# Layered token mixer with decayed attention heads and routed experts

A Trainium2 kernel in Tile, and a series of changes to it. Each change is traced through the code, then its result is given.

The kernel runs `depth` layers. Each layer draws its projection weights through `take`, which keeps three pieces ready; each piece is split into a high and a low float32r part and multiplied with the three matmuls of `mm3`. Other work, such as the modulation vectors of `ada_steps`, the attention parts `scores`, `values` and `back`, and the routing, is placed between pieces by `tick`, `defer` and `background`. A loop over 32 experts then gathers tokens into slots, applies the expert matrices and adds the weighted results onto `res`, and `tc.For_i(0, nov, 1)` treats the overflow blocks. Tiles come from rotating pools (30 slots in `u4`, seven each in `a4` and `t2`, eight PSUM banks), and `manual_schedule` keeps PE and SP in written order throughout.

## The inputs

The reference program's inputs, by name, type and shape:

~~~text
x: float32 [1, 256, 1024]
c: float32 [1, 1024]
ctx: float32 [1, 256, 1024]
c_ctx: float32 [1024]
w_ada: float32 [2, 1024, 6144]
b_ada: float32 [2, 6144]
g_mix: float32 [2, 1024]
g_ffn: float32 [2, 1024]
w_in: float32 [2, 1024, 7168]
w_s: float32 [2, 8, 128, 128]
b_s: float32 [2, 8, 128]
g_sgu: float32 [2, 1024]
decay_logit: float32 [2, 2, 4]
w_pa: float32 [2, 1024, 1024]
w_pb: float32 [2, 1024, 1024]
w_out: float32 [2, 1024, 1024]
w_group: float32 [2, 1024, 4]
b_group: float32 [2, 4]
w_erouter: float32 [2, 1024, 32]
b_erouter: float32 [2, 32]
w1: float32 [2, 32, 1024, 512]
w3: float32 [2, 32, 1024, 512]
w2: float32 [2, 32, 512, 1024]
g_final: float32 [1024]
~~~

## The kernel

This version passes the check below. Parts that the changes do not touch are left out, as marked.

~~~python
import math
from contextlib import ExitStack
import numpy as np
import concourse.bass as bass
import concourse.tile as tile
from concourse import mybir
from concourse.masks import make_identity
from concourse._compat import with_exitstack
F32 = mybir.dt.float32
F32R = mybir.dt.float32r
BF16 = mybir.dt.bfloat16
I32 = mybir.dt.int32
U32 = mybir.dt.uint32
AF = mybir.ActivationFunctionType
ALU = mybir.AluOpType
PSUM = bass.MemoryType.PSUM
DRAM = bass.MemoryType.DRAM
P = 128
D = 1024
KD = D // P
NX = 256
NTOK = 512
HEADS = 4
DK = 128
DV = 256
GRID_W = 64
EXPERTS = 32
GROUPS = 4
PER_GROUP = 8
FF = 512
CAP = 64
NBLK = EXPERTS + 16
EPS = 1e-6
U0, VA0, Q0, K0, V0, GR0, GA0, GB0 = 0, 1024, 2048, 2560, 3072, 4096, 5120, 6144
LOW = -3.0e38
PRE = (({29: 1, 52: 1, 55: 1, 57: 1, 60: 1, 62: 2, 64: 1, 68: 2, 76: 1}, 5, 9),
       ({4: 1, 8: 2, 12: 1, 18: 1, 33: 1, 38: 1, 47: 1, 50: 2, 58: 1, 59: 1, 60: 1, 61: 1, 63: 1, 65: 1, 73: 1, 74: 1, 75: 1}, 2, 12))
VA_FIRST = [(0, 0), (0, 1), (1, 0), (1, 1), (1, 2), (1, 3), (0, 2), (0, 3)]
RING = (25, 35)
KEPT = [dict(zip((*range(a, a + 5), *range(b, b + 4)), ("raw", "raw", "raw") + 3 * ("whi", "wlo"))) for a, b in ((12, 19), (24, 29))]
KEPT[1].update({8: "a4", 9: "a4", 10: "a4"})
AHEAD = (4, 3)
@with_exitstack
def hybrid_kernel(
    ctx: ExitStack,
# ... lines 46 to 49 left out
):
    nc = tc.nc
    depth = w_in.shape[0]
    V, S, G, T = nc.vector, nc.scalar, nc.gpsimd, nc.tensor
    const = ctx.enter_context(tc.tile_pool(name="const", bufs=1))
    u4 = ctx.enter_context(tc.tile_pool(name="u4", bufs=30))
    wp = ctx.enter_context(tc.tile_pool(name="wp", bufs=3))
    a4 = ctx.enter_context(tc.tile_pool(name="a4", bufs=7))
    t2 = ctx.enter_context(tc.tile_pool(name="t2", bufs=7))
    sm = ctx.enter_context(tc.tile_pool(name="sm", bufs=1))
    ps = ctx.enter_context(tc.tile_pool(name="ps", bufs=8, space=PSUM))
    dr = ctx.enter_context(tc.tile_pool(name="dr", bufs=1, space=DRAM))
    ctx.enter_context(tc.manual_schedule(engines={mybir.EngineType.PE, mybir.EngineType.SP}))
    cnt = [0]
    def nm(s):
        cnt[0] += 1
        return f"{s}_{cnt[0]}"
    def bank():
        return ps.tile([P, 512], F32, tag="mm", name=nm("mm"))
    def t2t(shape=(P, 512), dt=F32):
        return t2.tile(list(shape), dt, tag="t2", name=nm("t2"))
    def a4t(shape=(P, D), dt=F32):
        return a4.tile(list(shape), dt, tag="a4", name=nm("a4"))
    def u4t(shape=(P, D), dt=F32):
        return u4.tile(list(shape), dt, tag="u4", name=nm("u4"))
    def small(shape, dt=F32, tag=None, bufs=2):
        return sm.tile(list(shape), dt, tag=tag, name=nm(tag), bufs=bufs)
    def after(inst, gate):
        if gate is not None:
            tc.add_manual_dep(inst.ins, gate.ins.name,
                              mybir.DependencyInfo(mybir.DependencyClass.Sync, mybir.DependencyReason.DATA), reason="gate")
# ... lines 81 to 94 left out
    ident = const.tile([P, P], F32, name="ident")
    make_identity(nc, ident)
    iota = const.tile([P, P], F32, name="iota")
# ... lines 98 to 100 left out
    upper = const.tile([P, P], BF16, name="upper")
    V.tensor_scalar(out=upper, in0=after_p, scalar1=0.0, scalar2=None, op0=ALU.is_gt)
    ones_bf = const.tile([P, P], BF16, name="ones_bf")
    V.memset(ones_bf, 1.0)
    ones32 = const.tile([P, 32], F32, name="ones32")
    V.memset(ones32, 1.0)
    mhalf = const.tile([P, 8], F32, name="mhalf")
    V.memset(mhalf, -0.5)
    first_silu = small([P, 8], tag="first_silu", bufs=1)
    ada_d = [dr.tile([2, 6 * D], F32, name=f"ada{l}") for l in range(depth)]
    dec = const.tile([P, 16], F32, name="dec")
# ... lines 112 to 115 left out
    cst = const.tile([P, KD, 2], F32, name="cst")
    cst32 = u4t((P, KD, 32))
    V.memset(cst32, 0.0)
    gcol = const.tile([P, 4, KD], F32, name="gcol")
# ... lines 120 to 131 left out
    lg = const.tile([P, depth, 2, HEADS], F32, name="lg")
    lgf = lg.rearrange("p l d h -> p (l d h)")
    lgs = const.tile([P, 3, depth, HEADS], F32, name="lgs")
    def log_decay():
# ... lines 136 to 153 left out
        V.tensor_scalar(out=lgs[:, 2], in0=lg[:, :, 1], scalar1=float(NX), scalar2=None, op0=ALU.mult)
    def rsqrt(dst, src):
        n = src.shape[-1]
        G.tensor_tensor(out=dst, in0=src, in1=mhalf[:, 0:n], op=ALU.pow)
    def rms_of(ss):
        V.tensor_scalar(out=ss, in0=ss, scalar1=1.0 / D, scalar2=EPS, op0=ALU.mult, op1=ALU.add)
        rs = small([P, 1], tag="rs", bufs=4)
        rsqrt(rs, ss)
        return rs
    def rms_scale(xt):
        junk = t2t((P, D), BF16)
        ss = small([P, 1], tag="ss", bufs=4)
        S.activation(junk, xt, AF.Square, accum_out=ss)
        return rms_of(ss)
    low_by = [V]
    def split_w(raw, shape=(P, 4, 256), view=None):
        hi = wp.tile(list(shape), F32R, tag="whi", name=nm("whi"))
        lo = wp.tile(list(shape), F32R, tag="wlo", name=nm("wlo"))
        rv = raw if view is None else view
        S.activation(hi, rv, AF.Copy)
        low_by[0].tensor_tensor(out=lo, in0=rv, in1=hi.bitcast(F32), op=ALU.subtract)
        return hi, lo
    between = ExitStack()
    background = []
    deferred = []
    ticks = [0]
    def tick():
        ticks[0] += 1
        while deferred and deferred[0][0] <= ticks[0]:
            deferred.pop(0)[1]()
        if background and ticks[0] % (2 if layer[0] else 8):
            background.pop(0)()
    def defer(n, fn):
        deferred.append((ticks[0] + n, fn))
        deferred.sort(key=lambda d: d[0])
    def flush():
        while deferred:
            deferred.pop(0)[1]()
    def keep_busy(n):
        o = bank()
        for _ in range(n):
            T.matmul(o[:, 0:P], lhsT=ident, rhs=iota, start=True, stop=True)
    later = []
    def piece(src, c0, kh):
        raw = wp.tile([P, 4, 256], F32, tag="raw", name=nm("raw"))
        nc.sync.dma_start(raw, src[kh * 512:(kh + 1) * 512, c0:c0 + 256].rearrange("(k p) n -> p k n", p=P))
        return (lambda: split_w(raw)) if later else split_w(raw)
    def piece_wide(src, c0, q):
        raw = wp.tile([P, 2, 512], F32, tag="raw", name=nm("raw"))
        nc.sync.dma_start(raw, src[q * 256:(q + 1) * 256, c0:c0 + 512].rearrange("(k p) n -> p k n", p=P))
        return (lambda: split_w(raw, (P, 2, 512))) if later else split_w(raw, (P, 2, 512))
    def piece_vg(l, h, q):
        raw = wp.tile([P, 2, 2, DV], F32, tag="raw", name=nm("raw"))
        for i, c0 in enumerate((V0, GR0)):
            nc.sync.dma_start(raw[:, :, i], w_in[l, q * 256:(q + 1) * 256, c0 + h * DV:c0 + (h + 1) * DV].rearrange("(k p) n -> p k n", p=P))
        return split_w(raw.rearrange("p k i n -> p k (i n)"), (P, 2, 512))
    def piece_qk(l, h, kh):
        raw = wp.tile([P, 4, 2, P], F32, tag="raw", name=nm("raw"))
# ... lines 212 to 214 left out
        return (hi.rearrange("p (k i) e f -> p k (i e f)", i=2), lo.rearrange("p (k i) e f -> p k (i e f)", i=2))
    def mm3(out, sh, sl, mh, ml, first, last):
        T.matmul(out, lhsT=sh, rhs=mh, start=first, stop=False)
        T.matmul(out, lhsT=sh, rhs=ml, start=False, stop=False)
        return T.matmul(out, lhsT=sl, rhs=mh, start=False, stop=last)
    coming, ready, taken, layer, units = [], [], [0], [0], []
    def pump(n):
        l = layer[0]
        for _ in range(n):
# ... lines 224 to 232 left out
            elif tag and tag != "a4" and j < EXPERTS * 12 - 12:
                tl = wp.tile([P, 2, 512], F32, tag=tag, name=nm(tag))
# ... lines 235 to 243 left out
    def fill(n):
        while len(ready) < n and coming:
            ready.append(coming.pop(0)())
    def take():
        fill(3)
        taken[0] += 1
        pump(PRE[layer[0]][0].get(taken[0] - 1, 0))
        return ready.pop(0)
    def feat_major(jobs):
# ... lines 253 to 261 left out
        return os_, i
    def tok_half(jobs, os_, kh):
        wt = take()
        for o, (act, t0) in zip(os_, jobs):
# ... lines 266 to 268 left out
        return i
    def tok_quarter(jobs, os_, q, first, last, between=None):
        wt = take()
        for o, (act, t0, n) in zip(os_, jobs):
# ... lines 273 to 278 left out
    def tok_wide(jobs):
        os_ = [bank() for _ in jobs]
        for q in range(4):
            i = tok_quarter(jobs, os_, q, q == 0, q == 3)
            tick()
        return os_, i
    def tok_major(jobs):
        os_ = [bank()[:, 0:256] for _ in jobs]
        for kh in range(2):
            i = tok_half(jobs, os_, kh)
            tick()
        return os_, i
    def split_act(dst_hi, dst_lo, src, eng=None):
        S.activation(dst_hi, src, AF.Copy)
        (eng or G).tensor_tensor(out=dst_lo, in0=src, in1=dst_hi.bitcast(F32), op=ALU.subtract)
    def ada_bias(l, v):
        b = t2t((P, 256))
        G.memset(b, 0.0)
        nc.sync.dma_start(b[0:P:32, :], b_ada[l, v * D:(v + 1) * D].rearrange("(j n) -> j n", j=4))
        return b
    raws, nexts = [], []
    def ada_raw(l, v, k, alloc=u4t):
        raw = alloc((P, 4, 256))
        nc.sync.dma_start(raw, w_ada[l, k * P:(k + 1) * P, v * D:(v + 1) * D].rearrange("p (j n) -> p j n", j=4))
        return raw
    HALF = D // 2
# ... lines 305 to 313 left out
        def load():
            k = len(units_)
            raw = u4t((P, 2, HALF))
            nc.sync.dma_start(raw, w_ada[0, k * P:(k + 1) * P, 0:2 * D].rearrange("p (v n) -> p v n", v=2)[:, :, c * HALF:(c + 1) * HALF])
            units_.append(raw)
        def step(k):
            for v in range(2):
                for j in range(2):
                    g = 32 * (2 * v + j)
                    T.matmul(o[g:g + 32, 0:256], lhsT=cst32[:, k, :], rhs=units_[k][:, v, j * 256:(j + 1) * 256], start=(k == 0),
                             stop=(k == KD - 1), tile_position=(0, g))
# ... lines 325 to 339 left out
        return load, step, finish
    def ada_steps(l, v):
        streams = 1 if l == depth - 1 and v > 1 else 2
        acc = []
        def step(k):
            raw = raws.pop(0)
            for _ in range(min(len(nexts), (2 if not layer[0] and ticks[0] > 24 else 1) - len(raws))):
                raws.append(ada_raw(*nexts.pop(0), u4t if ticks[0] < 30 else a4t))
            for i in range(streams):
                if k == 0:
                    acc.append((u4t if ticks[0] < 24 else a4t)((P, 4, 256)))
                if k == 0 and i:
                    S.activation(acc[i], raw, AF.Copy, scale=cst[:, k, i:i + 1])
                elif k == 0:
                    V.tensor_scalar(out=acc[i], in0=raw, scalar1=cst[:, k, i:i + 1], scalar2=None, op0=ALU.mult)
                else:
                    V.scalar_tensor_tensor(out=acc[i], in0=raw, scalar=cst[:, k, i:i + 1], in1=acc[i], op0=ALU.mult, op1=ALU.add)
            if k == KD - 1:
                b = ada_bias(l, v)
                defer(2 if ticks[0] < 24 else 1, lambda: finish(b))
        def finish(b):
            o = bank()
            for i in range(streams):
                for j in range(4):
                    T.matmul(o[32 * j:32 * j + 32, i * 256:(i + 1) * 256], lhsT=ones32, rhs=acc[i][:, j], start=True, stop=True,
                             tile_position=(0, 32 * j))
            r = t2t((P, 2, 256))
            rv = r[:, 0:streams]
            V.tensor_tensor(out=rv, in0=o[:, 0:streams * 256].rearrange("p (i n) -> p i n", i=streams),
                            in1=b[:, None, :].to_broadcast([P, streams, 256]), op=ALU.add)
            if v < 2 or v == 3:
                defer(1, lambda: columns(r))
            if v == 4:
                g = t2t((P, 256))
                G.memset(g, 0.0)
                nc.sync.dma_start(g[0:P:32, :], g_ffn[l].rearrange("(j n) -> j n", j=4))
                V.scalar_tensor_tensor(out=rv, in0=rv, scalar=1.0, in1=g[:, None, :].to_broadcast([P, streams, 256]), op0=ALU.add, op1=ALU.mult)
            if v > 1:
                for i in range(streams):
                    G.dma_start(ada_d[l][i, v * D:(v + 1) * D].rearrange("(j n) -> j n", j=4), r[0:P:32, i])
        def columns(r):
            o2 = bank()
            for i in range(streams):
                for c_ in range(2):
                    T.transpose(o2[:, (2 * i + c_) * P:(2 * i + c_ + 1) * P], r[:, i, c_ * P:(c_ + 1) * P], ident)
            ada_cols(l, min(v, 2), lambda i: o2[:, 2 * i * P:2 * (i + 1) * P].rearrange("p (b j i) -> p b j i", b=2, j=4)[:, :, :, 0])
            if v == 3 and l == 0:
                defer(1, lambda: router_const(l))
        return [lambda k=k: step(k) for k in range(KD)]
    mods = [const.tile([P, 2, 3, KD], F32, name=f"mod{l}") for l in range(depth)]
    def ada_cols(l, v, col):
        for i in range(1 if l == depth - 1 and v > 1 else 2):
            V.tensor_copy(mods[l][:, i, v].rearrange("p (j b) -> p j b", j=4), col(i).rearrange("p b j -> p j b"))
            if v == 1:
                V.scalar_tensor_tensor(out=mods[l][:, i, 1], in0=mods[l][:, i, 1], scalar=1.0, in1=gcol[:, l],
                                       op0=ALU.add, op1=ALU.mult)
    def ada_planned(vectors):
        for l, v in vectors:
            background.extend(ada_steps(l, v))
            nexts.extend((l, v, k) for k in range(KD))
    ada_planned([(0, v) for v in range(2, 6)] + [(1, v) for v in range(4)])
    rc = const.tile([P, 2, 36], F32, name="rc")
    def router_const(l):
        for i in range(1 if l == depth - 1 else 2):
            o = bank()
            for k in range(KD):
                T.matmul(o[:, 0:36], lhsT=mods[l][:, i, 2, k:k + 1].to_broadcast([P, P]), rhs=wr[:, k], start=(k == 0), stop=(k == KD - 1))
            V.tensor_tensor(out=rc[:, i], in0=o[:, 0:36], in1=rc[:, i], op=ALU.add)
    wr = const.tile([P, KD, 36], F32, name="wr")
    def load_small():
        nc.sync.dma_start(dec, decay.rearrange("l d h -> (l d h)").partition_broadcast(P))
    def load_router(l):
        nc.sync.dma_start(wr[:, :, 32:36], w_group[l].rearrange("(k p) n -> p k n", p=P))
        nc.sync.dma_start(wr[:, :, 0:32], w_erouter[l].rearrange("(k p) n -> p k n", p=P))
        for i in range(2):
            nc.sync.dma_start(rc[:, i, 32:36], b_group[l].partition_broadcast(P))
            nc.sync.dma_start(rc[:, i, 0:32], b_erouter[l].partition_broadcast(P))
    def row_everywhere(tl):
        for hh in range(2):
            o = bank()
            T.matmul(o, lhsT=ones32[0:1, 0:1].to_broadcast([1, P]), rhs=tl[0:1, hh * 512:(hh + 1) * 512], start=True, stop=True)
            S.activation(tl[:, hh * 512:(hh + 1) * 512], o, AF.Copy)
    def load_gating(l):
        wsT = a4t((P, 8, P))
        wsr = a4t((P, 8, P))
        bsb = a4t((P, 8, P))
        nc.sync.dma_start(wsr, w_s[l].rearrange("g p q -> p g q"))
        nc.sync.dma_start(bsb, b_s[l].rearrange("g p -> (g p)").partition_broadcast(P).rearrange("q (g p) -> q g p", g=8))
        def turn():
            for hh in range(2):
                o = bank()
                for g in range(4):
                    T.transpose(o[:, g * P:(g + 1) * P], wsr[:, hh * 4 + g], ident)
                V.tensor_copy(wsT[:, hh * 4:hh * 4 + 4], o.rearrange("p (g q) -> p g q", g=4))
        return wsT, bsb, turn
    ms = {}
    def mod_slices(l, pc, gate=None):
        r = []
        for i in range(1 if l == depth - 1 else 2):
            tl = t2t((P, 2, 256))
            after(nc.sync.dma_start(tl, ada_d[l][i].rearrange("(v n) -> v n", v=6)[2:5:2, pc * 256:(pc + 1) * 256].partition_broadcast(P)), gate)
            r.append(tl)
        return r
    def out_piece(l, pc, kh):
        r = piece(w_out[l], pc * 256, kh)
        if kh and pc == 3:
            ms[l, pc] = mod_slices(l, pc)
        return r
    def out_wide(l, q):
        r = piece_wide(w_out[l], 0, q)
        if q > 1:
            ms[l, q - 2] = mod_slices(l, q - 2)
        return r
    def plan(l):
        for g, q in (VA_FIRST if l == 0 else [(g, q) for g in range(2) for q in range(4)]):
            coming.append(lambda g=g, q=q: piece_wide(w_in[l], VA0 + g * 512, q))
        for kh, src, cols in ([(kh, w_in, U0 + pc * 256) for pc in range(4) for kh in range(2)]
                              + [(kh, w, c0 + pc * 256) for pc in range(4) for w, c0 in ((w_in, GA0), (w_pa, 0)) for kh in range(2)]):
            coming.append(lambda kh=kh, src=src, cols=cols: piece(src[l], cols, kh))
        for h in range(HEADS):
            coming.extend([lambda kh=kh, h=h: piece_qk(l, h, kh) for kh in range(2)])
            coming.extend([lambda q=q, h=h: piece_vg(l, h, q) for q in range(4)])
        coming.extend([lambda kh=kh, c=c: piece(w_in[l], GB0 + c * 256, kh) for c in range(4) for kh in range(2)])
        coming.extend([lambda kh=kh, c=c: piece(w_pb[l], c * 256, kh) for c in range(4) for kh in range(2)])
        coming.extend([lambda q=q: out_wide(l, q) for q in range(4)])
        coming.extend([lambda kh=kh, c=c: out_piece(l, c, kh) for c in range(2, 4) for kh in range(2)])
    plan(0)
    for l in range(depth):
# ... lines 468 to 474 left out
        def normed(ts):
# ... lines 476 to 481 left out
            return r
        def turned_in(xx):
            xi = [u4t((P, 4, NX)) for _ in range(2)]
            for tt in range(2):
# ... lines 486 to 495 left out
        def modulated(i, xi, hi, lo_, k):
            h = xi[k // 4][:, k % 4]
            S.activation(hi, h, AF.Identity, scale=mod[:, i, 1, k:k + 1], bias=mod[:, i, 0, k:k + 1])
            V.tensor_scalar(out=h, in0=h, scalar1=mod[:, i, 1, k:k + 1], scalar2=mod[:, i, 0, k:k + 1], op0=ALU.mult, op1=ALU.add)
            (G if k % 4 == 3 else V).tensor_tensor(out=lo_, in0=h, in1=hi.bitcast(F32), op=ALU.subtract)
        def turned_bank(xx, o, kp, tt):
            for k in range(2):
                T.transpose(o[:, k * NX + tt * P:k * NX + (tt + 1) * P], xx[tt][:, (2 * kp + k) * P:(2 * kp + k + 1) * P], ident)
        def modulated_bank(i, o, tl, dst, kp, ways):
            for step in range(3):
                for k, w in ((2 * kp, ways[0]), (2 * kp + 1, ways[1])):
# ... lines 507 to 518 left out
        if not last:
# ... lines 520 to 531 left out
            for k in range(KD):
                hk = u4t((P, 2, NTOK), F32R)
                hx.append((hk[:, 0], hk[:, 1]))
            def mod_half(i, kh):
                for k in range(kh * 4, kh * 4 + 4):
                    modulated(i, xi[i], *(a[:, i * NX:(i + 1) * NX] for a in hx[k]), k)
# ... lines 538 to 576 left out
        else:
# ... lines 578 to 598 left out
            def ctx_part(kp):
                if kp % 2 == 0:
                    xc.append(u4t((P, 4, NX)))
                o = bank()
                for tt in range(2):
                    turned_bank(xc, o, kp, tt)
                modulated_bank(1, o, xc[-1], hc, kp, ("SSG", "VSG"))
            for kp in range(KD // 2):
                defer(8 + kp, lambda kp=kp: ctx_part(kp))
            defer(13, between.close)
            defer(14, lambda: load_router(1))
            def ada_rest():
                ada_planned([(1, 4), (1, 5)])
                raws.append(ada_raw(*nexts.pop(0), a4t))
            defer(15, ada_rest)
            defer(20, lambda: router_const(1))
        fj = [(f, hx, 0, nq) for f in range(2)]
        tj = [(hx, t * P) for t in range(nt)]
        tw = [(hx, t * P, 512) for t in range(nt)]
        vgj = tw + [(hc, t * P, DV) for t in range(2)] if last else tw
        qkj = fj + [(1, hc, 0, NX)] if last else fj
        def expert_weights(e):
            u = units[12 * e:12 * e + 12]
            return [lambda k: u[k // 2 * 2][:, k % 2], lambda k: u[k // 2 * 2 + 1][:, k % 2], lambda s: u[8 + s]]
# ... lines 623 to 702 left out
        for h in range(HEADS):
# ... lines 704 to 731 left out
            scs = []
            def scores(qk=qk, scs=scs, dself=dself, dcross=dcross):
                for s in range(ns):
                    keys = ((0, dself), (2, dcross)) if s == 0 else ((2, dself),)
# ... lines 736 to 746 left out
            def values(scs=scs, yb=yb, vh=vh, vl=vl, gr=gr):
# ... lines 748 to 750 left out
                for s in range(ns):
                    kts = range(4) if s == 0 else range(2)
                    o = bank()
                    for tt in range(2):
                        for kt in kts:
                            sh, sl = (scs[2 * s + kt // 2][:, part, kt % 2, tt * P:(tt + 1) * P] for part in range(2))
                            vk = kt if s == 0 else 2 + kt
                            mm3(o[:, tt * DV:(tt + 1) * DV], sh, sl, vh[:, vk], vl[:, vk], kt == 0, kt == kts[-1])
                    for tt in range(2):
                        V.bn_stats(st[:, 2 * s + tt], o[:, tt * DV:(tt + 1) * DV])
                        V.bn_aggr(mv[:, 2 * s + tt], st[:, 2 * s + tt])
                    V.tensor_scalar(out=rs[:, 2 * s:2 * s + 2], in0=mv[:, 2 * s:2 * s + 2, 1], scalar1=EPS, scalar2=None, op0=ALU.add)
                    rsqrt(rs[:, 2 * s:2 * s + 2], rs[:, 2 * s:2 * s + 2])
                    for tt in range(2):
                        t = 2 * s + tt
                        V.tensor_scalar(out=yb[:, t], in0=o[:, tt * DV:(tt + 1) * DV], scalar1=mv[:, t, 0:1], scalar2=rs[:, t:t + 1],
                                        op0=ALU.subtract, op1=ALU.mult)
                        G.tensor_tensor(out=yb[:, t], in0=yb[:, t], in1=gr[:, t], op=ALU.mult)
            def back(h=h, yb=yb):
                for f in range(2):
                    o = bank()
                    for t in range(nt):
                        T.transpose(o[:, t * P:(t + 1) * P], yb[:, t, f * P:(f + 1) * P], ident)
                    split_act(yT[2 * h + f][0], yT[2 * h + f][1], o[:, 0:nq], V)
            defer(1 if h or last else 2, scores)
            os_, _ = tok_wide(vgj)
            for t in range(4):
                split_act(vh[:, t], vl[:, t], os_[t][:, 0:DV], V)
            for t in range(nt):
                S.activation(gr[:, t], os_[t][:, DV:2 * DV], AF.Silu)
            defer(1, values)
            defer(3, back)
        sgb = []
        for pc in range(4):
# ... lines 785 to 810 left out
        X = mybir.AxisListType.X
# ... lines 812 to 828 left out
        ssq = small([P, 4, 4], tag="ssq", bufs=1)
        def residual(pc, ts, os_, ms):
            cs = slice(pc * 256, (pc + 1) * 256)
            for t, o in zip(ts, os_):
                V.tensor_tensor(out=o, in0=o, in1=ms[t // 2][:, 0], op=ALU.mult)
            for t, o in zip(ts, os_):
                done = V.tensor_tensor(out=res[t][:, cs], in0=res[t][:, cs], in1=o, op=ALU.add)
            for t, o in zip(ts, os_):
                (G if pc < 3 else V).tensor_tensor(out=h2[t][:, cs], in0=res[t][:, cs], in1=ms[t // 2][:, 1], op=ALU.mult)
            for t, o in zip(ts, os_):
                S.activation(o, res[t][:, cs], AF.Square, accum_out=ssq[:, t, pc:pc + 1])
            return done
        def turned(pc, ts):
            o = bank()
            for j, t in enumerate(ts):
                for f in range(2):
                    T.transpose(o[:, (2 * j + f) * P:(2 * j + f + 1) * P], h2[t][:, pc * 256 + f * P:pc * 256 + (f + 1) * P], ident)
            r = t2t()
            n = 2 * len(ts) * P
            S.activation(r[:, 0:n], o[:, 0:n], AF.Copy)
            return r
        def logits(pc, ts, r, o):
            for j, t in enumerate(ts):
                for f in range(2):
                    T.matmul(o[:, t * 36:(t + 1) * 36], lhsT=r[:, (2 * j + f) * P:(2 * j + f + 1) * P], rhs=wr[:, 2 * pc + f],
                             start=(f == 0), stop=(f == 1))
        def route_piece(pc):
            rs_ = [turned(pc, (2 * i, 2 * i + 1)) for i in range(ns)]
            def rest():
                o = bank()
                for i in range(ns):
                    logits(pc, (2 * i, 2 * i + 1), rs_[i], o)
                ov, lv = o[:, 0:nt * 36], lr[:, 0:nt].rearrange("p t e -> p (t e)")
                if pc == 0:
                    V.tensor_copy(lv, ov)
                else:
                    V.tensor_tensor(out=lv, in0=lv, in1=ov, op=ALU.add)
            return rest
        os_, _ = tok_wide([(mT[t // 2], t % 2 * P, 512) for t in range(nt)])
        for pc in range(2):
            done = residual(pc, range(nt), [o[:, pc * 256:(pc + 1) * 256] for o in os_], ms[l, pc])
            if pc == 0:
                ms[l, 2] = mod_slices(l, 2, done)
        waiting = []
        defer(1, lambda: waiting.append(route_piece(0)))
        defer(2, lambda: waiting.pop(0)())
        defer(3, lambda: waiting.append(route_piece(1)))
        os_, _ = tok_major([(mT[t // 2], t % 2 * P) for t in range(nt)])
        residual(2, range(nt), os_, ms[l, 2])
        wts = [take() for _ in range(2)]
        sh2 = []
        for i in range(ns):
            tl = u4t()
            nc.sync.dma_start(tl, ada_d[l][i, 3 * D:4 * D].partition_broadcast(P))
            sh2.append(tl)
        pump(PRE[l][1])
        def out_tile(t, amid=None):
# ... lines 886 to 894 left out
        def final(t):
            V.tensor_reduce(out=rs4[:, t:t + 1], in_=ssq[:, t], axis=X, op=ALU.add)
            V.tensor_scalar(out=rs4[:, t:t + 1], in0=rs4[:, t:t + 1], scalar1=1.0 / D, scalar2=EPS, op0=ALU.mult, op1=ALU.add)
            rsqrt(rs4[:, t:t + 1], rs4[:, t:t + 1])
        def scaled(t):
            S.activation(h2[t], h2[t], AF.Copy, scale=rs4[:, t:t + 1])
            G.tensor_tensor(out=h2[t], in0=h2[t], in1=sh2[t // 2], op=ALU.add)
        def first_part(t):
            h2h[t] = u4t((P, D), F32R)
            S.activation(h2h[t], h2[t], AF.Copy)
        def second_part(t, eng):
            h2l[t] = u4t((P, D), F32R)
            eng.tensor_tensor(out=h2l[t], in0=h2[t], in1=h2h[t].bitcast(F32), op=ALU.subtract)
        def scaled_at_once(t):
            V.scalar_tensor_tensor(out=h2[t], in0=h2[t], scalar=rs4[:, t:t + 1], in1=sh2[t // 2], op0=ALU.mult, op1=ALU.add)
# ... lines 910 to 913 left out
        def last_turned(t):
            tr[t] = turned(3, (t,))
            final(t)
        def last_logits(t):
            logits(3, (t,), tr[t], lob)
        for op in ("o0 r o1 R t0 o2 l0 t1 s0 O3 l2 t3 s1 l3" if nt == 4 else "o0 r t0 o1 R l0 t1 l1").split():
            t = int(op[1]) if op[1:] else None
            if op == "r":
                waiting.pop(0)()
                rest = route_piece(2)
            elif op == "R":
# ... lines 925 to 971 left out
        W = 2 * nt
# ... lines 973 to 993 left out
        def slots(e0, n, pm, src, ts):
            V.tensor_tensor(out=pm[:, ts, 0:n * CAP].rearrange("p t (e s) -> p t e s", e=n),
                            in0=iota[:, None, None, 1:CAP + 1].to_broadcast([P, ts.stop - ts.start, n, CAP]),
                            in1=src[:, ts, e0:e0 + n, None].to_broadcast([P, ts.stop - ts.start, n, CAP]), op=ALU.is_equal)
# ... lines 998 to 1020 left out
        def place(base, n, dst):
            for t in range(nt):
                V.tensor_scalar(out=dst[:, t, 0:n], in0=iota[:, 0:n], scalar1=base[:, 2 * t:2 * t + 1], scalar2=None, op0=ALU.is_equal)
                V.scalar_tensor_tensor(out=dst[:, t, 0:n], in0=iota[:, 0:n], scalar=base[:, 2 * t + 1:2 * t + 2], in1=dst[:, t, 0:n].bitcast(F32),
                                       op0=ALU.is_equal, op1=ALU.add)
        def dispatch_some(pm, n, xg, hh, o=None, ks=range(4)):
            o = o or bank()
            for k in ks:
# ... lines 1029 to 1041 left out
        def gathered(o, n):
            y = t2t()
            V.tensor_copy(y[0:n], o[0:n])
            return y
        def spread(y, n, xg, hh):
            o = bank()
            for k in range(4):
                T.transpose(o[:, k * n:(k + 1) * n], y[0:n].rearrange("n (a p j) -> n a j p", p=P, j=2)[:, k // 2, k % 2], ident[0:n, 0:n])
            S.activation(xg[:, hh * 4:hh * 4 + 4, 0:n], o[:, 0:4 * n].rearrange("p (k n) -> p k n", k=4), AF.Copy)
        def dispatch(pm, n, xg, hh):
            if split:
                spread(gathered(gather(pm, n, hh), n), n, xg, hh)
            else:
                dispatch_some(pm, n, xg, hh)
        def places(base, n):
            pm = t2t((P, 4, P), F32R)
            place(base, n, pm)
            return pm
        def quad_places(q):
            pm = a4t((P, 4, 256), F32R)
            slots(4 * q, 4, pm, where, slice(0, nt))
            return pm
        def quad_tiles():
            return [a4t((P, 4, 256)) for _ in range(2)]
        def quad_block(pm, xq, k, held):
# ... lines 1067 to 1074 left out
            if k % 2:
                S.activation(xq[k // 4][:, k % 4 - 1:k % 4 + 1], o.rearrange("p (k n) -> p k n", k=2), AF.Copy)
        def pair_places(pr):
            pm = t2t((P, 4, P), F32R)
            slots(2 * pr, 2, pm, where, slice(0, nt))
            return pm
        def combine_parts(pm, n, w, pt=None):
            o = bank()
            for t in range(nt):
# ... lines 1084 to 1094 left out
            return pt, sw
        def expert(xg, s0, wa, wb, wc, mid=None, after_in=None, after_turn=None, banks=1):
            o = bank()
            for k in range(KD):
                if mid and k in mid:
                    mid[k]()
                x = xg[k // 4][:, k % 4] if type(xg) is list else xg[:, k]
                for h, w in ((0, wb), (1, wa)):
                    T.matmul(o[h * 64:(h + 1) * 64, :], lhsT=x[:, s0:s0 + 64], rhs=w(k), start=(k == 0), stop=(k == KD - 1),
                             tile_position=(0, 64 * h))
            hh = t2t()
            S.activation(hh[0:64], o[64:128, :], AF.Silu)
            V.tensor_tensor(out=hh[0:64], in0=o[0:64, :], in1=hh[0:64], op=ALU.mult)
            if after_in:
                after_in()
            o = bank()
            for s in range(4):
                T.transpose(o[:, s * 64:(s + 1) * 64], hh[0:64, s * P:(s + 1) * P], ident[0:64, 0:64])
            hTt = t2t((P, 4, 64))
            S.activation(hTt, o[:, 0:256].rearrange("p (s n) -> p s n", s=4), AF.Copy)
            if after_turn:
                after_turn()
            o = [bank() for _ in range(banks)]
            for s in range(4):
                for n in range(2):
                    T.matmul(o[n % banks][n * 64:(n + 1) * 64, :], lhsT=hTt[:, s], rhs=wc(s)[:, n * 512:(n + 1) * 512],
                             start=(s == 0), stop=(s == 3), tile_position=(0, 64 * n))
            return [o[n % banks][n * 64:(n + 1) * 64, :] for n in range(2)]
        def weighted(o, e2, sw, ys):
            for n in range(2):
                src, w = o[n], sw[n * 64:(n + 1) * 64, e2:e2 + 1]
                dh, dl = (ys[n][e2 * 64:(e2 + 1) * 64, part] for part in range(2))
                S.activation(dh, src, AF.Copy, scale=w)
                V.scalar_tensor_tensor(out=dl, in0=src, scalar=w, in1=dh.bitcast(F32), op0=ALU.mult, op1=ALU.subtract)
        g2 = []
        def collected(pt, ys, n, t, hh):
            o = bank()
            for part in range(2):
                T.matmul(o, lhsT=pt[0:n, t * P:(t + 1) * P], rhs=ys[hh][0:n, part], start=(part == 0), stop=(part == 1))
            return o
        def gated(o, t, hh, eng):
            hs = slice(hh * 512, (hh + 1) * 512)
            y = t2t()
            V.tensor_tensor(out=y, in0=o, in1=g2[t // 2][:, hs], op=ALU.mult)
            eng.tensor_tensor(out=res[t][:, hs], in0=res[t][:, hs], in1=y, op=ALU.add)
        def collect(pt, ys, n, eng, which=slice(None)):
            for t, hh in [(t, hh) for t in range(nt) for hh in range(2)][which]:
                gated(collected(pt, ys, n, t, hh), t, hh, eng)
        if split:
            xg = [quad_tiles(), None]
            held0 = [bank() for _ in range(2)]
            for part in range(2):
                for k in range(4):
                    for t in range(nt):
# ... lines 1149 to 1177 left out
        def blocks():
# ... lines 1179 to 1212 left out
            V.tensor_copy(novi, oe[:, EXPERTS - 1:EXPERTS])
        def weights_of(pr):
            return lambda t: wml[:, t, 2 * pr:2 * pr + 2].rearrange("p e s -> p (e s)")
        todo, parts, pms = None, [None] * 17, [pm] + [None] * 16
        def slots_of(pr):
            return pms[pr // 2][:, :, pr % 2 * P:(pr % 2 + 1) * P] if split else pms[pr]
        def parts_of(pr):
            parts[pr] = combine_parts(slots_of(pr), P, weights_of(pr), a4t((P, NTOK), F32R) if pr == EXPERTS // 2 - 1 else None)
        held = []
        def blocks_of(q, ks):
            for k in ks:
                quad_block(pms[q], xg[q % 2], k, held)
        for e in range(EXPERTS):
# ... lines 1226 to 1230 left out
            def rest_of_pair():
                dispatch(pms[0], P, xg[0], 1)
                weights()
            def rest_of_quad():
                for k in (6, 7):
                    quad_block(pms[0], xg[0], k, held0)
                weights()
            mids = {2: lambda: [quad_block(pms[0], xg[0], k, held0) for k in (4, 5)], 3: rest_of_quad} if split else {4: rest_of_pair}
            def after_in(e=e, pr=pr, e2=e2, q=q, e4=e4, half=half, todo=todo, more=more, more4=more4):
                if split and q == EXPERTS // 4 - 1:
                    collect(*todo, P, G, (slice(0, 3), slice(3, 6), slice(0, 3), slice(4, 7))[e4])
# ... lines 1242 to 1253 left out
                elif more:
# ... lines 1255 to 1258 left out
                    half.append(dispatch_some(pms[pr + 1], P, xg[(pr + 1) % 2], e2, None, range(2)))
            def after_turn(e=e, pr=pr, e2=e2, q=q, e4=e4, half=half, todo=todo, more=more, more4=more4):
                if e == 1:
                    blocks()
# ... lines 1263 to 1288 left out
            if e4 == 1 and more4:
                pms[q + 1] = quad_places(q + 1)
                xg[(q + 1) % 2] = quad_tiles()
            if not last and e == EXPERTS - 1:
                routing.close()
                between.enter_context(tc.manual_schedule(engines=ENG3))
                plan(l + 1)
                later.append(1)
                fill(3)
                later.clear()
                for i in range(3):
                    ready[i] = ready[i]()
            o = expert(xg[(q if split else pr) % 2], (e4 if split else e2) * 64, *fs, mids if e == 0 else None, after_in, after_turn,
                       2 if e == EXPERTS - 1 else 1)
            if e2 == 0:
                ys = [a4t((P, 2, 512), F32R) for _ in range(2)]
            weighted(o, e2, parts[pr][1], ys)
            if e2:
                todo = (parts[pr][0], ys)
        if last:
            gfin = u4t()
            nc.sync.dma_start(gfin, g_final.partition_broadcast(P))
        keep_busy(6)
        os_ = {(t, hh): collected(*todo, P, t, hh) for hh in range(2) for t in range(2)}
        y10 = t2t()
        S.activation(y10, os_[1, 0], AF.Copy)
        G.tensor_tensor(out=y10, in0=y10, in1=g2[0][:, 0:512], op=ALU.mult)
        G.tensor_tensor(out=res[1][:, 0:512], in0=res[1][:, 0:512], in1=y10, op=ALU.add)
        for t, hh in ((0, 0), (0, 1), (1, 1)):
            gated(os_[t, hh], t, hh, V)
        nov = nc.values_load(novi[0:1, 0:1], min_val=0, max_val=16)
        cntr = small([P, 1], tag="cntr", bufs=1)
        V.memset(cntr, 0.0)
        with tc.If(nov > 0):
            with tc.For_i(0, nov, 1):
                oneh = small([P, 16], tag="oneh", bufs=1)
# ... lines 1325 to 1351 left out
                for wd, m in ((w1, KD), (w3, KD), (w2, 4)):
# ... lines 1353 to 1356 left out
                    for i in range(4):
                        tl = u4t((P, q, 1024 // q))
                        nc.sync.dma_start(tl, src[:, i])
                        tls.append(tl)
                    fs.append(lambda k, tls=tls, q=q: tls[k // q][:, k % q])
                o = expert(xo, 0, fs[0], fs[1], fs[2])
                yo = [u4t((P, 2, 512), F32R) for _ in range(2)]
                weighted(o, 0, so, yo)
                collect(po, yo, CAP, V)
                V.tensor_scalar(out=cntr, in0=cntr, scalar1=1.0, scalar2=None, op0=ALU.add)
        if not last:
            os_.update(((t, hh), collected(*todo, P, t, hh)) for t in range(2, nt) for hh in range(2))
            keep_busy(5)
        sq = small([P, 2, 2], tag="sq", bufs=1)
        junk = t2t((P, 512), BF16)
        def square(t, hh):
            S.activation(junk, res[t][:, hh * 512:(hh + 1) * 512], AF.Square, scale=D ** -0.5, accum_out=sq[:, t, hh:hh + 1])
        def scale_of(t):
            ss = small([P, 1], tag="ss", bufs=4)
            V.tensor_scalar(out=ss, in0=sq[:, t, 0:1], scalar1=sq[:, t, 1:2], scalar2=EPS, op0=ALU.add, op1=ALU.add)
            rs = small([P, 1], tag="rs", bufs=4)
            rsqrt(rs, ss)
            return rs
        for t in range(2):
            for hh in range(2):
                square(t, hh)
        scales = [scale_of(0), None]
        if not last:
            xx = [u4t() for _ in range(2)]
        for t in range(2):
            if t:
                scales[1] = scale_of(1)
            if not last:
                V.tensor_scalar(out=xx[t], in0=res[t], scalar1=scales[t], scalar2=None, op0=ALU.mult)
            else:
                for hh in range(2):
                    hs = slice(hh * 512, (hh + 1) * 512)
                    V.scalar_tensor_tensor(out=res[t][:, hs], in0=res[t][:, hs], scalar=scales[t], in1=gfin[:, hs], op0=ALU.mult, op1=ALU.mult)
                    nc.sync.dma_start(out_d[0, t * P:(t + 1) * P, hs], res[t][:, hs])
        if last:
            routing.close()
        rest_of = [] if last else [lambda t=t, hh=hh, o=os_[t, hh], f=gated: f(o, t, hh, G) for t in (2, 3) for hh in range(2)]
        xs = res
_INS = ['x', 'c', 'ctx', 'c_ctx', 'w_ada', 'b_ada', 'g_mix', 'g_ffn', 'w_in', 'w_s', 'b_s', 'g_sgu', 'decay_logit',
        'w_pa', 'w_pb', 'w_out', 'w_group', 'b_group', 'w_erouter', 'b_erouter', 'w1', 'w3', 'w2', 'g_final']
def _rotary_table():
    n_freq = DK // 4
    inv = (np.float32(10000.0) ** (-np.arange(n_freq, dtype=np.float32) / np.float32(n_freq))).astype(np.float32)
    rows = NX // GRID_W
    row = np.repeat(np.arange(rows, dtype=np.float32), GRID_W)
    col = np.tile(np.arange(GRID_W, dtype=np.float32), rows)
    ang = np.concatenate([row[:, None] * inv, col[:, None] * inv], axis=-1).T
    co, si = np.cos(ang), np.sin(ang)
    return np.stack([np.concatenate([co, co]), np.concatenate([si, -si])], axis=1).astype(np.float32)
def kernel(**inputs):
# ... lines 1412 to 1415 left out
    for name in _INS + ['rotary']:
        a = _rotary_table() if name == 'rotary' else np.ascontiguousarray(inputs[name])
        arrays[f"in_{name}_dram"] = a
        args.append(nc.dram_tensor(f"in_{name}_dram", a.shape, mybir.dt.from_np(a.dtype), kind="ExternalInput").ap())
    args.append(nc.dram_tensor("out_0_dram", (1, NX, D), F32, kind="ExternalOutput").ap())
# ... lines 1421 to 1425 left out
~~~

## The check

Each version is built for the chip and then run in the instruction-level simulator with its race detector on. The run must end, and the outputs must be finite and agree with the reference within bounds. A version can fail by a data race (a PSUM bank conflict among them), a semaphore race, a deadlock, NaN or inf, wrong values, a read of memory that it has not written, or a refusal by the build. The simulator fills memory that was never written with NaN and refuses most reads of bytes that still belong to an earlier tile. Tile gives a tile its slot at its first write; tiles of one tag take their slots in the order in which the code first writes them, while other ready work may be reordered; a deadlock over slots is found when the kernel is built.

## Change 1, to the kernel above

This one passes the check and is taken as given; a later change starts from it.

~~~diff
--- before.py
+++ after.py
@@ -36,6 +36,8 @@
 PRE = (({29: 1, 52: 1, 55: 1, 57: 1, 60: 1, 62: 2, 64: 1, 68: 2, 76: 1}, 5, 9),
        ({4: 1, 8: 2, 12: 1, 18: 1, 33: 1, 38: 1, 47: 1, 50: 2, 58: 1, 59: 1, 60: 1, 61: 1, 63: 1, 65: 1, 73: 1, 74: 1, 75: 1}, 2, 12))
 VA_FIRST = [(0, 0), (0, 1), (1, 0), (1, 1), (1, 2), (1, 3), (0, 2), (0, 3)]
+ADA = {t: 1 for t in (*range(1, 8), *range(9, 29), *(29 + 6 * h + i for h in range(4) for i in (1, 4, 5)), *range(53, 61), *range(61, 70, 2))}
+ADA.update({16: 2, 20: 2, 24: 2, 28: 2})
 RING = (25, 35)
 KEPT = [dict(zip((*range(a, a + 5), *range(b, b + 4)), ("raw", "raw", "raw") + 3 * ("whi", "wlo"))) for a, b in ((12, 19), (24, 29))]
 KEPT[1].update({8: "a4", 9: "a4", 10: "a4"})
@@ -181,7 +183,7 @@
         ticks[0] += 1
         while deferred and deferred[0][0] <= ticks[0]:
             deferred.pop(0)[1]()
-        if background and ticks[0] % (2 if layer[0] else 8):
+        for _ in range(min(len(background), ticks[0] % 2 if layer[0] else ADA.get(ticks[0], 0))):
             background.pop(0)()
     def defer(n, fn):
         deferred.append((ticks[0] + n, fn))
@@ -397,7 +399,7 @@
         for l, v in vectors:
             background.extend(ada_steps(l, v))
             nexts.extend((l, v, k) for k in range(KD))
-    ada_planned([(0, v) for v in range(2, 6)] + [(1, v) for v in range(4)])
+    ada_planned([(0, v) for v in range(2, 6)] + [(1, v) for v in (0, 1, 3)])
     rc = const.tile([P, 2, 36], F32, name="rc")
     def router_const(l):
         for i in range(1 if l == depth - 1 else 2):
@@ -433,11 +435,11 @@
                 V.tensor_copy(wsT[:, hh * 4:hh * 4 + 4], o.rearrange("p (g q) -> p g q", g=4))
         return wsT, bsb, turn
     ms = {}
-    def mod_slices(l, pc, gate=None):
+    def mod_slices(l, pc, eng=None):
         r = []
         for i in range(1 if l == depth - 1 else 2):
             tl = t2t((P, 2, 256))
-            after(nc.sync.dma_start(tl, ada_d[l][i].rearrange("(v n) -> v n", v=6)[2:5:2, pc * 256:(pc + 1) * 256].partition_broadcast(P)), gate)
+            (eng or nc.sync).dma_start(tl, ada_d[l][i].rearrange("(v n) -> v n", v=6)[2:5:2, pc * 256:(pc + 1) * 256].partition_broadcast(P))
             r.append(tl)
         return r
     def out_piece(l, pc, kh):
@@ -608,7 +610,7 @@
             defer(13, between.close)
             defer(14, lambda: load_router(1))
             def ada_rest():
-                ada_planned([(1, 4), (1, 5)])
+                ada_planned([(1, 2), (1, 4), (1, 5)])
                 raws.append(ada_raw(*nexts.pop(0), a4t))
             defer(15, ada_rest)
             defer(20, lambda: router_const(1))
@@ -763,16 +765,16 @@
                     rsqrt(rs[:, 2 * s:2 * s + 2], rs[:, 2 * s:2 * s + 2])
                     for tt in range(2):
                         t = 2 * s + tt
-                        V.tensor_scalar(out=yb[:, t], in0=o[:, tt * DV:(tt + 1) * DV], scalar1=mv[:, t, 0:1], scalar2=rs[:, t:t + 1],
-                                        op0=ALU.subtract, op1=ALU.mult)
-                        G.tensor_tensor(out=yb[:, t], in0=yb[:, t], in1=gr[:, t], op=ALU.mult)
+                        V.scalar_tensor_tensor(out=yb[:, t], in0=o[:, tt * DV:(tt + 1) * DV], scalar=mv[:, t, 0:1], in1=gr[:, t],
+                                               op0=ALU.subtract, op1=ALU.mult)
+                        S.activation(yb[:, t], yb[:, t], AF.Copy, scale=rs[:, t:t + 1])
             def back(h=h, yb=yb):
                 for f in range(2):
                     o = bank()
                     for t in range(nt):
                         T.transpose(o[:, t * P:(t + 1) * P], yb[:, t, f * P:(f + 1) * P], ident)
                     split_act(yT[2 * h + f][0], yT[2 * h + f][1], o[:, 0:nq], V)
-            defer(1 if h or last else 2, scores)
+            defer(2, scores)
             os_, _ = tok_wide(vgj)
             for t in range(4):
                 split_act(vh[:, t], vl[:, t], os_[t][:, 0:DV], V)
@@ -832,12 +834,11 @@
             for t, o in zip(ts, os_):
                 V.tensor_tensor(out=o, in0=o, in1=ms[t // 2][:, 0], op=ALU.mult)
             for t, o in zip(ts, os_):
-                done = V.tensor_tensor(out=res[t][:, cs], in0=res[t][:, cs], in1=o, op=ALU.add)
+                V.tensor_tensor(out=res[t][:, cs], in0=res[t][:, cs], in1=o, op=ALU.add)
             for t, o in zip(ts, os_):
                 (G if pc < 3 else V).tensor_tensor(out=h2[t][:, cs], in0=res[t][:, cs], in1=ms[t // 2][:, 1], op=ALU.mult)
             for t, o in zip(ts, os_):
                 S.activation(o, res[t][:, cs], AF.Square, accum_out=ssq[:, t, pc:pc + 1])
-            return done
         def turned(pc, ts):
             o = bank()
             for j, t in enumerate(ts):
@@ -866,9 +867,8 @@
             return rest
         os_, _ = tok_wide([(mT[t // 2], t % 2 * P, 512) for t in range(nt)])
         for pc in range(2):
-            done = residual(pc, range(nt), [o[:, pc * 256:(pc + 1) * 256] for o in os_], ms[l, pc])
-            if pc == 0:
-                ms[l, 2] = mod_slices(l, 2, done)
+            residual(pc, range(nt), [o[:, pc * 256:(pc + 1) * 256] for o in os_], ms[l, pc])
+        ms[l, 2] = mod_slices(l, 2, G)
         waiting = []
         defer(1, lambda: waiting.append(route_piece(0)))
         defer(2, lambda: waiting.pop(0)())
~~~

## Change 2, on top of change 1

~~~diff
--- before.py
+++ after.py
@@ -1127,11 +1127,25 @@
                 S.activation(dh, src, AF.Copy, scale=w)
                 V.scalar_tensor_tensor(out=dl, in0=src, scalar=w, in1=dh.bitcast(F32), op0=ALU.mult, op1=ALU.subtract)
         g2 = []
-        def collected(pt, ys, n, t, hh):
-            o = bank()
+        def weighted_gated(o, e2, sw, ys):
+            rows = slice(e2 * 64, (e2 + 1) * 64)
+            zs = [t2t()[rows] for _ in range(2)]
+            for n in range(2):
+                V.scalar_tensor_tensor(out=zs[n], in0=o[n], scalar=sw[n * 64:(n + 1) * 64, e2:e2 + 1], in1=g2[0][rows, n * 512:(n + 1) * 512],
+                                       op0=ALU.mult, op1=ALU.mult)
+            for n in range(2):
+                S.activation(ys[n][rows, 0], zs[n], AF.Copy)
+                V.tensor_tensor(out=ys[n][rows, 1], in0=zs[n], in1=ys[n][rows, 0].bitcast(F32), op=ALU.subtract)
+        def collected(pt, ys, n, t, hh, o=None):
+            fresh = o is None
+            o = bank() if fresh else o
             for part in range(2):
-                T.matmul(o, lhsT=pt[0:n, t * P:(t + 1) * P], rhs=ys[hh][0:n, part], start=(part == 0), stop=(part == 1))
+                T.matmul(o, lhsT=pt[0:n, t * P:(t + 1) * P], rhs=ys[hh][0:n, part], start=(fresh and part == 0), stop=(part == 1))
             return o
+        total = {}
+        def total_of(t, hh):
+            total[t, hh] = bank()
+            T.matmul(total[t, hh], lhsT=ident, rhs=res[t][:, hh * 512:(hh + 1) * 512], start=True, stop=False)
         def gated(o, t, hh, eng):
             hs = slice(hh * 512, (hh + 1) * 512)
             y = t2t()
@@ -1298,24 +1312,43 @@
                 later.clear()
                 for i in range(3):
                     ready[i] = ready[i]()
-            o = expert(xg[(q if split else pr) % 2], (e4 if split else e2) * 64, *fs, mids if e == 0 else None, after_in, after_turn,
+            if last and e == EXPERTS - 1:
+                mids = {k: lambda t=t, hh=hh: total_of(t, hh) for k, t, hh in ((3, 0, 0), (5, 0, 1), (6, 1, 0), (7, 1, 1))}
+            o = expert(xg[(q if split else pr) % 2], (e4 if split else e2) * 64, *fs, mids if e in (0, EXPERTS - 1) and (last or e == 0) else None, after_in, after_turn,
                        2 if e == EXPERTS - 1 else 1)
             if e2 == 0:
                 ys = [a4t((P, 2, 512), F32R) for _ in range(2)]
-            weighted(o, e2, parts[pr][1], ys)
+            (weighted_gated if last and not more else weighted)(o, e2, parts[pr][1], ys)
             if e2:
                 todo = (parts[pr][0], ys)
         if last:
             gfin = u4t()
             nc.sync.dma_start(gfin, g_final.partition_broadcast(P))
         keep_busy(6)
-        os_ = {(t, hh): collected(*todo, P, t, hh) for hh in range(2) for t in range(2)}
-        y10 = t2t()
-        S.activation(y10, os_[1, 0], AF.Copy)
-        G.tensor_tensor(out=y10, in0=y10, in1=g2[0][:, 0:512], op=ALU.mult)
-        G.tensor_tensor(out=res[1][:, 0:512], in0=res[1][:, 0:512], in1=y10, op=ALU.add)
-        for t, hh in ((0, 0), (0, 1), (1, 1)):
-            gated(os_[t, hh], t, hh, V)
+        os_ = {(t, hh): collected(*todo, P, t, hh, total.get((t, hh))) for hh in range(2) for t in range(2)}
+        sq = small([P, 2, 2], tag="sq", bufs=1)
+        mean = small([P, 2], tag="mean", bufs=1)
+        bst = small([P, 2, 6], tag="bst", bufs=1)
+        rs2 = small([P, 2], tag="rs2", bufs=1)
+        def square(t, hh, src):
+            S.activation(t2t((P, 512), BF16), src, AF.Square, scale=D ** -0.5, accum_out=sq[:, t, hh:hh + 1])
+        def squares():
+            for hh in range(2):
+                square(0, hh, total[0, hh])
+                V.bn_stats(bst[:, hh], total[1, hh])
+            V.bn_aggr(mean, bst.rearrange("p a b -> p (a b)"))
+            V.scalar_tensor_tensor(out=rs2[:, 1:2], in0=mean[:, 0:1], scalar=mean[:, 0:1], in1=mean[:, 1:2], op0=ALU.mult, op1=ALU.add)
+            V.tensor_tensor(out=rs2[:, 0:1], in0=sq[:, 0, 0:1], in1=sq[:, 0, 1:2], op=ALU.add)
+            V.tensor_scalar(out=rs2, in0=rs2, scalar1=EPS, scalar2=None, op0=ALU.add)
+        if last:
+            squares()
+        else:
+            y10 = t2t()
+            S.activation(y10, os_[1, 0], AF.Copy)
+            G.tensor_tensor(out=y10, in0=y10, in1=g2[0][:, 0:512], op=ALU.mult)
+            G.tensor_tensor(out=res[1][:, 0:512], in0=res[1][:, 0:512], in1=y10, op=ALU.add)
+            for t, hh in ((0, 0), (0, 1), (1, 1)):
+                gated(os_[t, hh], t, hh, V)
         nov = nc.values_load(novi[0:1, 0:1], min_val=0, max_val=16)
         cntr = small([P, 1], tag="cntr", bufs=1)
         V.memset(cntr, 0.0)
@@ -1362,8 +1395,16 @@
                 o = expert(xo, 0, fs[0], fs[1], fs[2])
                 yo = [u4t((P, 2, 512), F32R) for _ in range(2)]
                 weighted(o, 0, so, yo)
-                collect(po, yo, CAP, V)
+                if last:
+                    for (t, hh), to in total.items():
+                        o, y = collected(po, yo, CAP, t, hh), t2t()
+                        V.tensor_tensor(out=y, in0=o, in1=g2[0][:, hh * 512:(hh + 1) * 512], op=ALU.mult)
+                        V.tensor_tensor(out=to, in0=to, in1=y, op=ALU.add)
+                else:
+                    collect(po, yo, CAP, V)
                 V.tensor_scalar(out=cntr, in0=cntr, scalar1=1.0, scalar2=None, op0=ALU.add)
+            if last:
+                squares()
         if not last:
             os_.update(((t, hh), collected(*todo, P, t, hh)) for t in range(2, nt) for hh in range(2))
             keep_busy(5)
~~~

The change gates the last layer's final pair before collecting it, accumulates that pair onto `res` in the PSUM banks of `total`, and computes statistics in `squares`. Two things are to be checked: whether the values finally scaled and stored to `out_d` include what `total` holds, and whether `res` holds every earlier pair's contribution when `total_of` copies it.

In the last layer `total_of` copies `res` into four PSUM banks by a matmul with `ident` and `start=True`. `collected` then receives such a bank as `o`, so `fresh` is false and its two matmuls add the last pair, experts 30 and 31, inside the bank. The branch `if last:` with `squares()` takes the place of the `y10` lines and the calls of `gated` that added this pair to `res`. In the overflow loop, `V.tensor_tensor(out=to, in0=to, in1=y, op=ALU.add)` also adds to the bank only.

The unchanged lines that follow define `square` and `sq` anew, sum the squares of `res[t]`, and store a product whose input is `in0=res[t][:, hs]`. None of them reads `total`, and `rs2` is read only inside `squares`.

`total_of` runs inside expert 31, at `k` of 3, 5, 6 and 7. Whatever `res` holds then goes into banks that no store reads, so that place decides nothing. Tokens of experts 30 and 31, and of overflow blocks, reach `out_d` without those terms and with a scale computed without them.

Verdict: it gives wrong values.

Result: the version gave wrong values.

~~~text
output 0 (1, 256, 1024): relative error 3.545e-02 (under 2e-2 is asked for); farthest at (0, 4, 372): -0.884859561920166 for 6.208058834075928
~~~

## Change 3, to the kernel above

~~~diff
--- before.py
+++ after.py
@@ -837,7 +837,6 @@
                 (G if pc < 3 else V).tensor_tensor(out=h2[t][:, cs], in0=res[t][:, cs], in1=ms[t // 2][:, 1], op=ALU.mult)
             for t, o in zip(ts, os_):
                 S.activation(o, res[t][:, cs], AF.Square, accum_out=ssq[:, t, pc:pc + 1])
-            return done
         def turned(pc, ts):
             o = bank()
             for j, t in enumerate(ts):
~~~

The change removes `return done` from `residual`, so that `mod_slices(l, 2, done)` receives `None` as its gate. Two things are to be checked: whether every use of the value that `residual` returns accepts `None`, and whether the load of `ms[l, 2]` is ordered against the earlier holders of its `t2` slots without the gate in `after`.

`residual` keeps `done` as a local name and now ends with `None`. The printed code binds its value in one place, the loop `for pc in range(2):`; the call for piece 2 discards it. From the loop it goes only to `mod_slices(l, 2, done)` and on to `after`, where `if gate is not None:` skips the added dependency. Each of these uses accepts `None`.

The gate was the last V addition of piece 0. `ms[l, 0]` has a later reader, the G product with `ms[t // 2][:, 1]`, so the gate never covered the tile's last use. A `t2` slot passes on only after every access of its former tile, with or without the gate.

In layer 0, `ms[l, 0]` and `ms[l, 1]` hold four of seven slots. What their readers need from SP, such as the four quarters of `tok_wide` and the tiles' own loads, stands earlier on it. The waits for slots are those of the kernel above, which passes, and removing a dependency adds no wait that could close a circle.

Verdict: it passes the check.

Result: the version passed the check.

## Change 4, to the kernel above

~~~diff
--- before.py
+++ after.py
@@ -437,7 +437,7 @@
         r = []
         for i in range(1 if l == depth - 1 else 2):
             tl = t2t((P, 2, 256))
-            after(nc.sync.dma_start(tl, ada_d[l][i].rearrange("(v n) -> v n", v=6)[2:5:2, pc * 256:(pc + 1) * 256].partition_broadcast(P)), gate)
+            nc.sync.dma_start(tl, ada_d[l][i].rearrange("(v n) -> v n", v=6)[2:5:2, pc * 256:(pc + 1) * 256].partition_broadcast(P))
             r.append(tl)
         return r
     def out_piece(l, pc, kh):
~~~

The change issues the DMA in `mod_slices` without the `after` call, leaving the argument `gate` unused. Two things are to be checked: whether the load of `ms[l, 2]` still waits for the earlier holders of its `t2` slots, and whether SP, in its written order, reaches that load and the weight loads behind it without a circular wait.

`after` added one dependency per DMA, from the last V addition of piece 0 to it, and only where `gate` was given. Of the printed calls only `mod_slices(l, 2, done)` gives one; those in `out_piece` and `out_wide` lose nothing. A slot is handed over at the new tile's first write, after every access of the former tile. That includes the G product with `ms[t // 2][:, 1]`, which is written after the addition the gate named. The load still waits for those holders wherever it takes over their slots.

`fill(3)` keeps two pieces beyond the one being taken. When SP comes to this load, the pieces of `tok_wide` and both halves of piece 2 are already ahead of it. In layer 0 the new pair and the four tiles of `ms[l, 0]` and `ms[l, 1]` make six, against `bufs=7`. Those four are freed by the two `residual` calls, which need the banks of `tok_wide` and no later load. Behind it on SP come the halves of piece 3 and `ms[l, 3]`, which neither call reads. Every wait traced here points to work written earlier, and taking a dependency away adds none.

Verdict: it passes the check.

Result: the version passed the check.

## Change 5, to the kernel above

~~~diff
--- before.py
+++ after.py
@@ -442,7 +442,7 @@
         return r
     def out_piece(l, pc, kh):
         r = piece(w_out[l], pc * 256, kh)
-        if kh and pc == 3:
+        if kh:
             ms[l, pc] = mod_slices(l, pc)
         return r
     def out_wide(l, q):
~~~

The change makes `out_piece` call `mod_slices` for piece 2 as well as piece 3, while the gated load of `ms[l, 2]` after the first `residual` stays. Two things are to be checked: whether the additional `t2` tiles get and release slots without a circular wait on SP, and whether `residual(2, ...)` reads from `ms[l, 2]` tiles that have been loaded and are still live.

`fill(3)` keeps the piece being taken and two more, so `out_piece(l, 2, 1)` runs at the take of `q` 3, inside `tok_wide`. It puts the raw weight load on SP first and then, in layer 0, two `t2` loads. `ms[l, 0]` and `ms[l, 1]` hold four slots, so the pair makes six against `bufs=7`. No printed line reads this pair: its only accesses are its own DMAs, and its slots come free when these complete. The gated pair would make eight, and it can take over those slots or the ones that `residual` for piece 0 frees. Should SP wait for a slot there, `residual` for piece 0 frees two; the weights it depends on, up to `q` 3, were loaded before, so SP waits for nothing behind it.

`ms[l, 2] = mod_slices(l, 2, done)` replaces the entry after that first `residual`. `residual(2, range(nt), os_, ms[l, 2])` looks it up after `tok_major` and gets the gated pair. The later `out_piece` calls set only key 3. Both pairs read the same slice of `ada_d[l]`, whose vectors `ms[l, 0]` read before. The gated tiles stay live through their V and G products, which wait for the DMA through the tile.

Verdict: it passes the check.

Result: the version passed the check.
